# Two-layer decoder step with attention, pooling and gathered product-key expert layers

A Trainium2 kernel in raw Bass, and a series of changes to it. Each change is traced through the code, then its result is given.

The tensor, vector and scalar engines each walk the same list of pieces through their own `front`: the first part in plain order, the rest at places that `AGENDA` fixes inside the expert loops. SP walks the whole list in plain order. Tensor-engine jobs take PSUM banks 0 to 4 in the order of `psum_jobs`, and `bank_full` and `bank_emptied` pass each bank between writer and reader. In the expert loops the vector engine searches for indices, GpSimd gathers `peer_u` and `peer_v` rows into `RING`, and `product` multiplies each u row with the token's row. The scalar engine applies Gelu to the dots, `weigh` on the vector engine makes the gates, the scalar engine makes diagonals from them, and the tensor engine accumulates v rows into banks 6 and 7 (0 and 1 for the last sample task), which `add_unit` adds to `X`. Counted semaphores order the engines, and `step` with `dve_chain` orders vector instructions among themselves.

## The inputs

The reference program's inputs, by name, type and shape:

~~~text
x_prompt: float32 [1, 512, 1024]
x_sample: float32 [8, 1, 1024]
state_conv: float32 [1, 8, 2, 512]
state_win_k: float32 [1, 8, 1024, 8, 64]
state_win_v: float32 [1, 8, 1024, 8, 64]
state_pool: float32 [1, 8, 15, 1024]
norm_mix: float32 [2, 1024]
w_in_ab: float32 [1, 1024, 3072]
conv_w: float32 [1, 3, 512]
w_out_ab: float32 [1, 1024, 1024]
pool_w: float32 [1, 4, 256, 256]
pool_b: float32 [1, 4, 256]
pool_scale: float32 [1, 1024]
norm_ffn: float32 [2, 1024]
peer_wq: float32 [2, 1024, 2048]
peer_subkeys: float32 [2, 8, 2, 128, 128]
peer_u: float32 [2, 16384, 1024]
peer_v: float32 [2, 16384, 1024]
norm_final: float32 [1024]
~~~

## The kernel

This version passes the check below. Parts that the changes do not touch are left out, as marked.

~~~python
import concourse.bass as bass
from concourse import mybir
from concourse.alu_op_type import AluOpType as ALU
from contextlib import ExitStack
import math
f32 = mybir.dt.float32
u32 = mybir.dt.uint32
i32 = mybir.dt.int32
ACT = mybir.ActivationFunctionType
AX = mybir.AxisListType
P = 128
D = 1024
KD = D // P
SEQ = 512
T = SEQ // P
B = 8
L = 2
NH = 8
HD = 64
DA = NH * HD
CA = DA // P
PAST = 1024
PH = 8
HC = 2 * PH
NK = 128
NE = NK * NK
TOP = 16
EPS = 1e-6
NEG = -1e30
LOWEST = -3.0e38
POOL_W = (2, 4, 8, 16)
NG = len(POOL_W)
GW = D // NG
PS = max(POOL_W) - 1
WC = P
NW = 3
BT = T // 2
BN = BT * P
HT_N = BN + B
NB = 5
ACC_BANK = 6
U_SLOTS = 5
V_SLOTS = 8
DIAGS = 4
SETS = 4
PAIRS = TOP // 2
LOW = PH * B
SAMPLE_ROWS = 65
LOC = (P, P, SAMPLE_ROWS)
TASKS = T * PH + 1
NORMS = ((1, 2, 0), (1, 2, 0), (3, 4), (3, 4), (1, 2), (1, 2), (3, 4, 0), (3, 4, 0), (1,), (2,), (3,), (4,), (0,))
FINAL = 8
def has_sample(l, b):
    return (l, b) in ((0, 0), (1, 1))
def pieces(l, b):
    out = []
    e = 4 * l + 2 * b
    def norm(e):
        out.extend([(("squares", e), 2), (("normed", e), 2)])
    def transposed(e):
        for j in range(BT):
            for half in range(2):
                out.append((("hT", e, j, half), 1))
        if has_sample(l, b):
            out.append((("hT", e, "s", 0), 1))
    norm(e)
    if (l, b) == (0, 0):
# ... lines 68 to 74 left out
        for j in range(BT):
            out.append((("kn", b, j), 1))
        out.append((("own",), 1))
        for kind in ("attend", -1), ("exp", 0), ("count", 0):
            out.append(((kind[0], b, kind[1]), 1))
        gated = [("p", b, kind, c) for kind in "cxb" for c in range(CA)]
        for m in range(BT * NH + 1):
            out.append((("attend", b, m), 0.9))
            out.append((("exp", b, m + 1), 0.9))
            if m < 8:
                out.append((gated[m], 2.8))
                out.append((("qrep", m), 1))
            elif m == 8:
                out.append((("tails", b), 1))
                out.append((("weights",), 1))
            else:
                if m < 13:
                    out.append((gated[m - 1], 2.8))
                out.append((("so", m - 9), 1))
            out.append((("count", b, m + 1), 0.9))
        out.append((("gathered",), 1))
        for c in range(KD):
            out.append((("wo", b, c), 2.8))
        for half in range(2):
            for j in range(BT):
                out.append((("wt", b, j, half), 1))
            if b == 0:
                out.append((("wt", b, "s", half), 1))
    elif l == 0:
        transposed(e)
        for kind in "qk":
# ... lines 106 to 109 left out
        for j in range(BT):
            out.append((("kn", b, j), 1))
        for kind in ("attend", -1), ("exp", 0), ("count", 0):
            out.append(((kind[0], b, kind[1]), 1))
        gated = [("p", b, kind, c) for kind in "cxb" for c in range(CA)]
        for m in range(BT * NH + 1):
            out.append((("attend", b, m), 0.9))
            out.append((("exp", b, m + 1), 0.9))
            if m < 12:
                out.append((gated[m], 2.8))
            out.append((("count", b, m + 1), 0.9))
        out.append((("tails", b), 1))
# ... lines 122 to 152 left out
EARLY = 4
def opening():
    todo = pieces(0, 0)
    n = [piece for piece, _ in todo].index(("sc", 0, 0, EARLY - 1)) + 1
    return [piece for piece, _ in todo[:n]], todo[n:]
AHEAD = TOP // 2
HALF = TOP // 2
def searched_at(task):
    return (task - 1) * TOP - AHEAD
def agenda():
    found = {}
    def spread(todo, start, end):
        scale = (end - start) / sum(n for _, n in todo)
        at = float(start)
        for piece, n in todo:
            found.setdefault(math.floor(at), []).append(piece)
            at += n * scale
# ... lines 170 to 182 left out
AGENDA = agenda()
def closing():
    found = {}
    for t in range(T - 1):
        found[TASKS + (t + 1) * PH, 6] = [("squares", FINAL + t)]
        found[TASKS + (t + 1) * PH, 10] = [("normed", FINAL + t)]
    found[L * TASKS - 1, 8] = [("squares", FINAL + T - 1)]
    return found
CLOSING = closing()
def is_sample(tau):
    return tau % TASKS == T * PH
def steps(tau):
    return PAIRS if is_sample(tau) else TOP
def first(tau):
    return tau * TOP - tau // TASKS * (TOP - PAIRS)
def places(tau, k):
    n = TOP // steps(tau)
    return range(k * n, (k + 1) * n)
def jobs_of(piece):
    kind = piece[0]
    if kind in ("hT", "p", "v", "kn", "wo", "wt", "skT", "pp", "pps", "pl", "q", "sc"):
        return [piece]
    if kind == "small":
        return [("conv_state",), ("conv_w",)]
    if kind == "own":
        return [("kns",), ("qns",)]
    if kind == "tails":
        return [("us",)] if piece[1] == 0 else [("utail",)]
    if kind == "attend":
        b, m = piece[1:]
        out = []
        if m + 1 < BT * NH:
            out.append(("s", b, m + 1))
        if 0 <= m < BT * NH:
            out.append(("pT", b, m))
        if m >= 1 and (m - 1) % NH == NH - 1:
            out.append(("yT", b, (m - 1) // NH))
        return out
    if kind in ("qrep", "so"):
        return [piece]
    if kind == "weights":
        return [("ssT",), ("spT",)]
    return []
def all_pieces():
    return [piece for l in range(L) for b in range(2) for piece, _ in pieces(l, b)]
def chunk_list():
    return [piece for piece in all_pieces() if piece[0] in ("p", "v", "wo", "q")]
def psum_jobs():
    names = [job for piece in all_pieces() for job in jobs_of(piece)]
    return {name: (i % NB, i // NB) for i, name in enumerate(names)}
def build(nc, x_prompt, x_sample, state_conv, state_win_k, state_win_v, state_pool, norm_mix, w_in_ab,
          conv_w, w_out_ab, pool_w, pool_b, pool_scale, norm_ffn, peer_wq, peer_subkeys, peer_u, peer_v,
          norm_final, y_prompt, y_sample, conv_prompt, conv_sample, win_k_prompt, win_k_sample,
          win_v_prompt, win_v_sample, pool_prompt, pool_sample):
    JOBS = psum_jobs()
    ctx = ExitStack()
    with ctx:
        def sb(name, shape, dt=f32):
            return ctx.enter_context(nc.sbuf_tensor(name, shape, dt))
        def sem(name):
            return ctx.enter_context(nc.semaphore(name))
        X = sb("X", [P, T + 1, D])
        H = sb("H", [P, (T + 1) * D])
        Hv = H[:, :].rearrange("p (s d) -> p s d", d=D)
        HT = sb("HT", [P, KD, HT_N])
        SC = sb("SC", [P, T * HC * NK + 2 * NK])
        RING = sb("RING", [P, (U_SLOTS + V_SLOTS) * D])
        WCH = sb("WCH", [P, NW, KD, WC])
        KT = sb("KT", [P, CA, SEQ])
        VN = sb("VN", [P, T, DA])
        YT = sb("YT", [P, KD, HT_N])
        SKT = sb("SKT", [P, HC, NK])
        G = sb("G", [P, D])
        hrep = sb("hrep", [P, D])
        ident = sb("ident", [P, P])
        COUNT = sb("COUNT", [P, T, P])
        MASKED = sb("MASKED", [P, T, P])
        POOL_CUR = sb("POOL_CUR", [P, NG, P])
        POOL_PREV = sb("POOL_PREV", [P, NG, P])
        POOL_FIRST = sb("POOL_FIRST", [P, NG, P])
        POOL_STATE_M = sb("POOL_STATE_M", [P, NG, B])
        POOL_NEW_M = sb("POOL_NEW_M", [P, NG, B])
# ... lines 265 to 279 left out
        W = sb("W", [P, 4 * 2 * NK])
# ... lines 281 to 287 left out
        ci = sb("ci", [P, TOP], u32)
        cij = sb("cij", [P, 2, TOP], u32)
        cijf = sb("cijf", [P, 2, TOP])
        picked = sb("picked", [P, 2, TOP])
        cs = sb("cs", [P, SETS, TOP])
        ncs = sb("ncs", [P, SETS])
        idx = sb("idx", [P, SETS, TOP], u32)
        ex = sb("ex", [P, SETS, TOP])
        exsum = sb("exsum", [P, SETS])
        rsum = sb("rsum", [P, 2])
        dots = sb("dots", [P, SETS, TOP])
        act_h = sb("act_h", [P, SETS, TOP])
        gate = sb("gate", [P, SETS, TOP])
        u_rows = RING[:, 0:U_SLOTS * D].rearrange("p (s d) -> p s d", d=D)
        v_rows = RING[:, U_SLOTS * D:].rearrange("p (s d) -> p s d", d=D)
        KV = 3 * DA
        kv = RING[:, 0:2 * KV].rearrange("p (a t n) -> p a t n", a=2, t=3)
        prod = RING[:, 2 * KV:3 * KV]
        masked = (RING[:, 3 * KV:3 * KV + DA], prod[:, 0:DA])
        o = 3 * KV + DA
        sk_nat0 = RING[:, o:o + HC * P].rearrange("p (h d) -> p h d", h=HC)
        o += HC * P
        q_s, k_s, v_s, unew = (RING[:, o + n * DA:o + (n + 1) * DA] for n in range(4))
        o += 4 * DA
        conv_rows = RING[0:3 * CA, o:o + P]
# ... lines 313 to 318 left out
        UW = BN + 2
# ... lines 320 to 324 left out
        Y = SC[:, o:o + 2 * DA].rearrange("p (a n) -> p a n", a=2)
        S = H[:, 3 * D:4 * D].rearrange("p (a n) -> p a n", a=2)
        PT = H[:, 4 * D:5 * D].rearrange("p (a n) -> p a n", a=2)
# ... lines 328 to 346 left out
        POOL_STEPS = 8 + 5 * NG
        o += 2 * DA
        S_all = SC[:, o:o + 3 * B * NH].rearrange("p (t b h) -> p t b h", t=3, b=B)
        o += 3 * B * NH
        SP_ = SC[:, o:o + 2 * P + SAMPLE_ROWS]
        o += 2 * P + SAMPLE_ROWS
        SPT = SC[:, o:o + 3 * B * NH].rearrange("p (t n) -> p t n", t=3)
        assert o + 3 * B * NH <= T * HC * NK
        CHUNKS = chunk_list()
        PSUM = ctx.enter_context(nc.psum_tensor("PSUM", [P, 8, 512], f32))
        bank_full = [sem(f"bank_full{b}") for b in range(NB)]
        bank_emptied = [sem(f"bank_emptied{b}") for b in range(NB)]
        x_loaded = sem("x_loaded")
        x2_loaded = sem("x2_loaded")
        g_loaded = sem("g_loaded")
        small_loaded = sem("small_loaded")
        sk_loaded = sem("sk_loaded")
        w_loaded = [sem(f"w_loaded{n}") for n in range(NW)]
        kv_loaded = [sem(f"kv_loaded{n}") for n in range(2)]
        pool_loaded = sem("pool_loaded")
        sample_moved = [sem(f"sample_moved{n}") for n in range(2)]
# ... lines 368 to 380 left out
        rows_normed = sem("rows_normed")
        kv_cleared = sem("kv_cleared")
        max_ready = sem("max_ready")
        exp_ready = sem("exp_ready")
# ... lines 385 to 405 left out
        def bank(name):
            return PSUM[:, JOBS[name][0], :]
        def wait_full(eng, name):
            b, use = JOBS[name]
            eng.wait_ge(bank_full[b], use + 1)
        def emptied(ins, name):
            ins.then_inc(bank_emptied[JOBS[name][0]], 1)
        def wait_emptied(eng, name):
            b, use = JOBS[name]
            eng.wait_ge(bank_emptied[b], use + 1)
        def task(l, i, h):
            return l * TASKS + i * PH + h
        def sample_task(l):
            return l * TASKS + T * PH
        def unit(l, n):
            return l * (T + 1) + n
        def rows_by(e, n=None):
            return sum(len(slots) for slots in NORMS[:e]) + (len(NORMS[e]) if n is None else n)
        def wait_chunk(eng, piece):
            n = CHUNKS.index(piece)
            eng.wait_ge(w_loaded[n % NW], 16 * (n // NW + 1))
            return WCH[:, n % NW, :, :]
        block = ctx.enter_context(nc.Block())
        @block.sync
        def _(sp):
            stores = [0]
            def store(out, src):
                stores[0] += 16
                sp.dma_start(out, src).then_inc(stored, 16)
            def load_chunk(n):
                piece = CHUNKS[n]
                if piece[0] == "p":
                    src = w_in_ab[0, "bcxqk".index(piece[2]) * CA + piece[3]]
                elif piece[0] == "v":
                    src = w_in_ab[0, 5 * CA + piece[2]]
                elif piece[0] == "wo":
                    src = w_out_ab[0, piece[2]]
                else:
                    src = peer_wq[piece[1], piece[3]]
                sp.dma_start(WCH[:, n % NW, :, :], src).then_inc(w_loaded[n % NW], 16)
            def load_norm(e):
                if e:
                    sp.wait_ge(rows_normed, rows_by(e - 1))
                src = norm_final.unsqueeze(0) if e == FINAL else (norm_ffn if e % 2 else norm_mix)[e // 4:e // 4 + 1, :]
                sp.dma_start(G[:], src.to_broadcast([P, D])).then_inc(g_loaded, 16)
            def load_kv(n):
                b, a = n % B, n % 2
                cache, own = (state_win_k, k_s) if n < B else (state_win_v, v_s)
                if n >= 2:
                    if n - 2 < B:
                        sp.wait_ge(k_scored, n - 1)
                    else:
                        wait_full(sp, ("so", n - 2 - B))
                sp.dma_start(kv[:, a, 0, :], cache[0, b, PAST - P:PAST, :]).then_inc(kv_loaded[a], 16)
                sp.dma_start(kv[:, a, 1, :], cache[0, b, PAST - 4 * P:PAST, :].rearrange("(r s) n -> r s n", s=4)[:, 0, :]).then_inc(kv_loaded[a], 16)
                sp.dma_start(kv[0:64, a, 2, :], cache[0, b, :, :].rearrange("(r s) n -> r s n", s=16)[:, 0, :]).then_inc(kv_loaded[a], 16)
                sp.dma_start(kv[64:65, a, 2, :], own[b:b + 1, :]).then_inc(kv_loaded[a], 16)
            def front(piece):
                kind = piece[0]
                if piece in CHUNKS and CHUNKS.index(piece) + NW < len(CHUNKS):
                    wait_full(sp, piece)
                    load_chunk(CHUNKS.index(piece) + NW)
                if kind == "normed":
                    load_norm(piece[1] + 1)
                if kind == "v" and piece[2] == CA - 1:
                    for c in range(CA):
                        wait_emptied(sp, ("v", piece[1], c))
                    for t in range(BT * piece[1], BT * piece[1] + BT):
                        store(win_v_prompt[0, t * P:(t + 1) * P, :], VN[:, t, :])
                if kind == "kn":
                    t = piece[1] * BT + piece[2]
                    wait_emptied(sp, piece)
                    sp.dma_start(win_k_prompt[0, t * P:(t + 1) * P, :], Y[:, t % 2, :]).then_inc(kstage_stored[t % 2], 16)
                if kind == "own":
                    wait_emptied(sp, ("kns",))
                    for c in range(CA):
                        wait_emptied(sp, ("v", 0, c))
                    sp.wait_ge(kv_cleared, 1)
                    load_kv(0)
                    load_kv(1)
                if kind == "qrep":
                    load_kv(piece[1] + 2)
                if kind == "so" and piece[1] + 2 < B:
                    load_kv(B + piece[1] + 2)
                if piece == ("tails", 0):
                    wait_emptied(sp, ("us",))
                    for out, src in ((win_k_sample[0, :, PAST - 1, :], k_s), (win_v_sample[0, :, PAST - 1, :], v_s),
                                     (conv_sample[0, :, 1, :], unew)):
                        sp.dma_start(out, src[0:B, :]).then_inc(own_stored, 16)
                if piece == ("tails", 1):
                    wait_emptied(sp, ("utail",))
                    sp.dma_start(conv_prompt[0, 0, :, :], utail[0:2, :]).then_inc(tail_stored, 16)
                if kind == "sc" and has_sample(*piece[1:3]) and piece[3] % 2 == 1:
                    h = piece[3] // 2
                    wait_emptied(sp, piece)
                    for at in (0, LOW):
                        sp.dma_start(sc64[at + h * B:at + (h + 1) * B, :], sc_s[0:B, h % 2, :, :].rearrange("p c k -> p (c k)")).then_inc(sample_moved[h % 2], 16)
                if kind == "scored" and has_sample(*piece[1:3]):
                    for h in range(2 * PH):
                        sp.dma_start(hrep[h * B:(h + 1) * B, :], Hv[0:B, 0, :]).then_inc(hrep_moved, 16)
                if piece == ("squares", 4):
                    wait_emptied(sp, ("yT", 1, BT - 1))
                    wait_full(sp, ("q", 0, 1, HC - 1))
                    sp.wait_ge(stored, stores[0])
                    sp.dma_start(sk_nat1, peer_subkeys[1]).then_inc(sk_loaded, 16)
                    sp.dma_start(poolw, pool_w[0]).then_inc(pool_loaded, 16)
                    sp.dma_start(pscale, pool_scale[0:1, :].to_broadcast([P, D])).then_inc(pool_loaded, 16)
                    sp.dma_start(pbias, pool_b.rearrange("o g n -> o (g n)").to_broadcast([P, D])).then_inc(pool_loaded, 16)
                if piece == ("squares", 6):
                    wait_full(sp, ("q", 1, 0, HC - 1))
                    sp.dma_start(pstate[0:B * PS, :], state_pool[0].rearrange("b j n -> (b j) n")).then_inc(state_loaded, 16)
                if piece == ("normed", 6):
                    sp.dma_start(pool_prompt[0, 0, :, :], Hv[P - PS:P, T, :]).then_inc(pool_stored, 16)
                    sp.dma_start(pool_sample[0, :, PS - 1, :], Hv[0:B, 0, :]).then_inc(pool_stored, 16)
            for t in range(BT):
                sp.dma_start(X[:, t + 1, :], x_prompt[0, t * P:(t + 1) * P, :]).then_inc(x_loaded, 16)
            sp.wait_ge(consts, 1)
            sp.dma_start(X[0:B, 0, :], x_sample.rearrange("b s d -> (b s) d")).then_inc(x_loaded, 16)
            load_norm(0)
            for n in range(NW):
                load_chunk(n)
            sp.dma_start(conv_rows, conv_w[0].rearrange("i (c p) -> (i c) p", p=P)).then_inc(small_loaded, 16)
            sp.dma_start(conv_st_rows, state_conv[0].rearrange("b j n -> (b j) n")).then_inc(small_loaded, 16)
            sp.dma_start(sk_nat0, peer_subkeys[0]).then_inc(sk_loaded, 16)
            for t in range(BT, T):
                sp.dma_start(X[:, t + 1, :], x_prompt[0, t * P:(t + 1) * P, :]).then_inc(x2_loaded, 16)
            store(conv_sample[0, :, 0, :], state_conv[0, :, 1, :])
            store(pool_sample[0, :, 0:PS - 1, :], state_pool[0, :, 1:PS, :])
            for piece in all_pieces():
                front(piece)
            for t in range(T):
                sp.wait_ge(rows_normed, rows_by(FINAL + t))
                store(y_prompt[0, t * P:(t + 1) * P, :], Hv[:, t + 1, :])
            sp.wait_ge(rows_normed, rows_by(FINAL + T))
            store(y_sample.rearrange("b s d -> (b s) d"), Hv[0:B, 0, :])
            sp.wait_ge(stored, stores[0])
            sp.wait_ge(pool_stored, 32)
# ... lines 543 to 548 left out
        def _(pool):
            made = [0]
            def step(ins):
                made[0] += 1
                ins.then_inc(pool_consts, 1)
                pool.wait_ge(pool_consts, made[0])
            def keep(ap, base, cm, pattern, fill=0.0, op=ALU.is_ge):
                step(nc.gpsimd.affine_select(out=ap, in_=ap, compare_op=op, fill=fill, base=base,
                                             pattern=pattern, channel_multiplier=cm))
# ... lines 558 to 578 left out
            for src, out in ((state_win_k, win_k_sample), (state_win_v, win_v_sample)):
                for b in range(B):
# ... lines 581 to 586 left out
                    n += 1
            def gather(rows, slots, table, landed, tau, k):
                use = first(tau) + k
                at = pidx[:, k:k + 1] if is_sample(tau) else idx[:, tau % SETS, k:k + 1]
                pool.indirect_dma_start(
                    rows[:, use % slots, :], None, table.rearrange("l e d -> (l e) d"),
                    bass.IndirectOffsetOnAxis(ap=at, axis=0),
                ).then_inc(landed[use % slots], 16)
            def gather_u(tau, k):
                pool.wait_ge(u_freed, first(tau) + k + 1)
                gather(u_rows, U_SLOTS, peer_u, u_landed, tau, k)
            def gather_v(tau, k):
                if k % 2 == 0:
                    pool.wait_ge(v_freed, first(tau) + k + 2)
                gather(v_rows, V_SLOTS, peer_v, v_landed, tau, k)
            pool.wait_ge(idx_ready, 1)
# ... lines 603 to 609 left out
                    if follows and place in [places(tau + 1, k)[0] for k in range(steps(tau + 1))]:
                        gather_u(tau + 1, place * steps(tau + 1) // TOP)
                    if place in [places(tau, k)[-1] for k in range(steps(tau))]:
                        gather_v(tau, place * steps(tau) // TOP)
        @block.tensor
        def _(pe):
            opened = []
            def open_bank(name):
                b, use = JOBS[name]
                assert len(opened) == use * NB + b, name
                opened.append(name)
                if use:
                    pe.wait_ge(bank_emptied[b], use)
                return PSUM[:, b, :]
            def close_bank(ins, name):
                ins.then_inc(bank_full[JOBS[name][0]], 1)
            def transposes(name, width, pieces):
                out = open_bank(name)
                for n, src in enumerate(pieces):
                    rows, cols = src.shape
                    last = nc.tensor.transpose(out[0:cols, n * width:n * width + rows], src, ident[0:rows, 0:rows])
                close_bank(last, name)
            def chunks(row, n=4):
                return [row[:, c * P:(c + 1) * P] for c in range(n)]
            def wait_rows(l, b, e):
                for j in range(BT):
                    for half in range(2):
                        wait_emptied(pe, ("hT", e, j, half))
                if has_sample(l, b):
                    wait_emptied(pe, ("hT", e, "s", 0))
            def across(piece, width, rows=HT):
                w = wait_chunk(pe, piece)
                out = open_bank(piece)
                for k in range(KD):
                    last = nc.tensor.matmul(out[:, 0:width], w[:, k, :], rows[:, k, 0:width],
                                            start=(k == 0), stop=(k == KD - 1))
                close_bank(last, piece)
            def along(piece, rows, tiles, sample):
                w = wait_chunk(pe, piece)
                out = open_bank(piece)
# ... lines 650 to 655 left out
            def scores(b, m):
                j, h = divmod(m, NH)
                t = b * BT + j
                lo = HD * (h % 2)
                out = open_bank(("s", b, m))
                close_bank(nc.tensor.matmul(out[:, 0:(t + 1) * P], qT[lo:lo + HD, h // 2, j * P:(j + 1) * P],
                                            KT[lo:lo + HD, h // 2, 0:(t + 1) * P], start=True, stop=True), ("s", b, m))
# ... lines 663 to 683 left out
            def gather_heads(b):
                wait_emptied(pe, ("so", b))
                for c in range(CA):
                    last = nc.tensor.matmul(PSUM[:, 6, c * B + b:c * B + b + 1],
                                            masked[b % 2][0:NH, c * P:(c + 1) * P], ones[0:NH, :], start=True, stop=True)
                last.then_inc(sy_done, 1)
            def sample_query(b):
                if b == 0:
                    wait_emptied(pe, ("qns",))
                    pe.wait_ge(consts, 3)
                out = open_bank(("qrep", b))
                close_bank(nc.tensor.matmul(out[:, :], sel[0:B, b, :], q_s[0:B, :], start=True, stop=True), ("qrep", b))
# ... lines 696 to 708 left out
            def sample_output(b):
                if b == 0:
                    wait_emptied(pe, ("spT",))
                pe.wait_ge(kv_loaded[b % 2], 64 * (B // 2 + b // 2 + 1))
                out = open_bank(("so", b))
                for c in range(3):
# ... lines 715 to 760 left out
            def front(piece):
# ... lines 762 to 852 left out
                if kind == "sc":
# ... lines 854 to 860 left out
                    close_bank(last, piece)
            def accumulate(k, tau, n, out_n, opens, closes, bank0=ACC_BANK):
                use = first(tau) + k
                pe.wait_ge(v_landed[use % V_SLOTS], 16 * (use // V_SLOTS + 1))
                pe.wait_ge(diag_ready, use + 1)
                for half in range(2):
                    last = nc.tensor.matmul(PSUM[0:out_n, bank0 + half, :], diag[0:n, k % DIAGS, 0:out_n],
# ... lines 868 to 871 left out
            def tile_unit(l, i):
                if unit(l, i):
                    pe.wait_ge(acc_added, unit(l, i))
                for h in range(PH):
                    for k in range(TOP):
                        accumulate(k, task(l, i, h), P, P, h == 0, h == PH - 1)
                        for piece in AGENDA.get(task(l, i, h) * TOP + k, ()):
                            front(piece)
# ... lines 880 to 901 left out
        def _(act):
            def copy_out(name, out, src, scale=1.0):
                wait_full(act, name)
                emptied(nc.scalar.activation(out, src, ACT.Copy, scale=scale), name)
            def wide(name, n=4, width=P):
                return bank(name)[:, 0:n * width].rearrange("p (c n) -> p c n", c=n)
            def two_tiles(piece, n=P):
                return bank(piece)[:, 0:BT * n].rearrange("p (t n) -> p t n", t=BT)
# ... lines 910 to 919 left out
            def exponentials(b, m):
                w = (b * BT + m // NH + 1) * P
                act.wait_ge(max_ready, b * BT * NH + m + 1)
                nc.scalar.activation(S[:, m % 2, 0:w], S[:, m % 2, 0:w], ACT.Exp,
                                     bias=negm[:, m % 2:m % 2 + 1]).then_inc(exp_ready, 1)
# ... lines 925 to 986 left out
            def gates(par, tau):
                act.wait_ge(cs_ready, tau + 1)
                nc.scalar.activation(ex[:, par, :], cs[:, par, :], ACT.Exp, bias=ncs[:, par:par + 1],
                                     accum_out=exsum[:, par:par + 1]).then_inc(gates_exp, 1)
            def activate(tau, half):
                n = steps(tau) // 2
                part = slice(half * n, (half + 1) * n)
                act.wait_ge(u_freed, first(tau) + (half + 1) * n + U_SLOTS)
                nc.scalar.activation(act_h[:, tau % SETS, part], dots[:, tau % SETS, part], ACT.Gelu).then_inc(gelu_done, 1)
            def diagonal(tau, k):
                if 2 * k % steps(tau) == 0:
                    act.wait_ge(gate_ready, 2 * tau + 2 * k // steps(tau) + 1)
                selector, n = (sel_b[:], B) if is_sample(tau) else (ident[:], P)
                act.wait_ge(v_freed, first(tau) + k + 1 + V_SLOTS - DIAGS)
                nc.scalar.activation(diag[:, k % DIAGS, 0:n], selector, ACT.Copy,
                                     scale=gate[:, tau % SETS, k:k + 1]).then_inc(diag_ready, 1)
            def between(tau, place):
                if place == 1:
                    activate(tau, 1)
                    if tau + 1 < L * TASKS:
                        gates((tau + 1) % SETS, tau + 1)
                for piece in CLOSING.get((tau, place), ()):
                    front(piece)
                if place == 9 and tau + 1 < L * TASKS:
                    activate(tau + 1, 0)
                if tau or place:
                    for piece in AGENDA.get(tau * TOP + place - 1, ()):
                        front(piece)
# ... lines 1015 to 1028 left out
        def _(dve):
            chain = {"n": 0}
            def step(ins):
                chain["n"] += 1
                ins.then_inc(dve_chain, 1)
                dve.wait_ge(dve_chain, chain["n"])
            V = nc.vector
            def squares(e):
# ... lines 1037 to 1042 left out
                dve.wait_ge(dve_chain, chain["n"])
                V.tensor_scalar(ss[:], ss[:], 1.0 / D, EPS, ALU.mult, ALU.add).then_inc(squares_ready, 1)
            def normed_rows(e):
                dve.wait_ge(root_ready, e + 1)
# ... lines 1047 to 1055 left out
            step(V.memset(sc64[:], 0.0))
            V.memset(RING[:, 0:2 * KV], 0.0).then_inc(kv_cleared, 1)
            dve.wait_ge(pool_consts, 8)
            t0 = S[:, 0, :].rearrange("p (a b) -> p a b", a=T)
# ... lines 1060 to 1089 left out
            def sample_placed(l):
                for n in range(2):
                    dve.wait_ge(sample_moved[n], 16 * PH * (l + 1))
# ... lines 1093 to 1149 left out
            def counted(b, m):
                j, h = divmod(m, NH)
                t = b * BT + j
                n = (t + 1) * P
                dve.wait_ge(exp_ready, b * BT * NH + m + 1)
                V.tensor_tensor_reduce(out=S[:, m % 2, 0:n], in0=S[:, m % 2, 0:n],
                                       in1=COUNT[:, T - 1 - t:T, :].rearrange("p a b -> p (a b)"), scale=1.0, scalar=0.0,
                                       op0=ALU.mult, op1=ALU.add, accum_out=den[:, t % 2, h:h + 1]).then_inc(probs_ready, 1)
            def attention_normed(t):
                dve.wait_ge(probs_ready, (t + 1) * NH)
# ... lines 1160 to 1165 left out
            def attend(b, m):
                if m + 1 < BT * NH:
                    masked_scores(b, m + 1)
                if m >= 1 and (m - 1) % NH == NH - 1:
                    attention_normed(b * BT + (m - 1) // NH)
            def sample_scored(b):
                dve.wait_ge(kv_loaded[b % 2], 64 * (b // 2 + 1))
                wait_full(dve, ("qrep", b))
                if b:
# ... lines 1175 to 1178 left out
                V.tensor_reduce(S_all[:, :, b, :], prod.rearrange("p (t h d) -> p t h d", t=3, h=NH), AX.X,
                                ALU.add).then_inc(k_scored, 1)
            def sample_weights():
                R = B * NH
                NS = 2 * P + SAMPLE_ROWS
# ... lines 1184 to 1205 left out
            def sample_gathered():
                dve.wait_ge(sy_done, B)
                V.tensor_copy(YT[:, CA:2 * CA, BN:HT_N],
                              PSUM[:, 6, 0:CA * B].rearrange("p (c b) -> p c b", c=CA)).then_inc(sy_moved, 1)
            def projected(b, j, half):
                piece = ("wt", b, j, half)
# ... lines 1212 to 1240 left out
            def front(piece):
                kind = piece[0]
                if kind == "squares":
                    if piece[1] == 2:
                        dve.wait_ge(x2_loaded, 16 * BT)
                    if piece[1] == 3:
                        dve.wait_ge(tail_stored, 16)
                    if piece[1] == 7:
                        dve.wait_ge(pool_stored, 32)
                    squares(piece[1])
                if kind == "normed":
                    normed_rows(piece[1])
                    if piece[1] == 0:
                        pool_matrices()
                if kind == "small":
                    conv_consts()
                if kind == "p" and piece[2] == "x":
                    conv_input(piece[1], piece[3])
                if kind == "p" and piece[2] == "b":
                    convolved(piece[1], piece[3])
                if kind == "attend":
                    attend(*piece[1:])
                if kind == "count" and piece[2] < BT * NH:
                    counted(*piece[1:])
                if kind == "qrep":
                    sample_scored(piece[1])
                if kind == "weights":
                    sample_weights()
                if kind == "so":
                    sample_output(piece[1])
                if kind == "gathered":
                    sample_gathered()
                if kind == "wt":
                    projected(*piece[1:])
                if kind == "pl":
                    pool_added(*piece[1:])
                if piece == ("mixed", 0):
                    dve.wait_ge(rows_normed, rows_by(4))
                    V.tensor_copy(prev_rows, Hv[:, BT, :]).then_inc(prev_saved, 1)
                    dve.wait_ge(prev_saved, 1)
                if kind == "sc":
                    key_scores(*piece[1:])
            def search(part, src, st, offset, paired):
                sums = cand.rearrange("p (a b) -> p a b", a=TOP)
                sc = src.rearrange("p (c k) -> p c k", c=2)
# ... lines 1286 to 1309 left out
                if part == 8:
                    V.tensor_scalar(ncs[:, st:st + 1], cs[:, st, 0:1], -1.0, None, ALU.mult).then_inc(cs_ready, 1)
                    step(V.max_index(ci[:, 8:16], cs[:, st, 8:16], candw))
                if part == 9:
# ... lines 1314 to 1320 left out
                if part == 11:
                    step(V.tensor_tensor(onehot[:], onehot[:], sif[:].unsqueeze(2).to_broadcast([P, 2, TOP, TOP]), ALU.mult))
                if part == 12:
                    step(V.tensor_reduce(picked[:], onehot[:], AX.X, ALU.add))
                    step(V.tensor_scalar(picked[:, 0, :], picked[:, 0, :], float(NK), float(offset), ALU.mult, ALU.add))
                if part == 13 and paired:
                    V.tensor_tensor(pidx[0:LOW, :], pairs(picked[:, 0, :], True), pairs(picked[:, 1, :], True), ALU.add)
                    V.tensor_tensor(pidx[LOW:P, :], pairs(picked[:, 0, :], False), pairs(picked[:, 1, :], False),
                                    ALU.add).then_inc(idx_ready, 1)
                elif part == 13:
                    V.tensor_tensor(idx[:, st, :], picked[:, 0, :], picked[:, 1, :], ALU.add).then_inc(idx_ready, 1)
            def product(tau, row, k):
                round_, s = divmod(first(tau) + k, U_SLOTS)
                dve.wait_ge(u_landed[s], 16 * (round_ + 1))
                V.tensor_tensor_reduce(out=u_rows[:, s, :], in0=u_rows[:, s, :], in1=row, scale=1.0, scalar=0.0,
                                       op0=ALU.mult, op1=ALU.add,
                                       accum_out=dots[:, tau % SETS, k:k + 1]).then_inc(u_freed, 1)
            def pairs(ap, low):
                return ap.rearrange("p (j two) -> p j two", two=2)[0:LOW, :, 0] if low else \
                    ap.rearrange("p (j two) -> p j two", two=2)[LOW:P, :, 1]
            def weigh(tau, half):
                st, n = tau % SETS, steps(tau) // 2
                part = slice(half * n, (half + 1) * n)
                if half == 0:
                    dve.wait_ge(gates_exp, tau + 1)
                    step(V.reciprocal(rsum[:, tau % 2:tau % 2 + 1], exsum[:, st:st + 1]))
                    if is_sample(tau):
                        V.tensor_copy(pex[0:LOW, :], pairs(ex[:, st, :], True))
                        step(V.tensor_copy(pex[LOW:P, :], pairs(ex[:, st, :], False)))
                weights = pex[:, part] if is_sample(tau) else ex[:, st, part]
                dve.wait_ge(gelu_done, 2 * tau + half + 1)
                V.scalar_tensor_tensor(out=gate[:, st, part], in0=weights, scalar=rsum[:, tau % 2:tau % 2 + 1],
                                       in1=act_h[:, st, part], op0=ALU.mult, op1=ALU.mult).then_inc(gate_ready, 1)
            Xf = X[:, :, :].rearrange("p s d -> p (s d)")
            def add_unit(tau, at, n=P, bank0=ACC_BANK):
                dve.wait_ge(v_freed, V_SLOTS + first(tau))
                for half in range(2):
                    row = Xf[0:n, at + half * 512:at + half * 512 + 512]
                    last = V.tensor_tensor(row, PSUM[0:n, bank0 + half, :], row, ALU.add)
                last.then_inc(acc_added, 1)
            NT = 2 * NK
            def search_step(at):
                n, part = divmod(at, TOP)
                l, place = divmod(n, TASKS)
                if n >= L * TASKS:
                    return
                if part == 0:
                    if place == T * PH:
                        sample_placed(l)
                    elif place % (BT * PH) < PH:
                        h = place % PH
                        wait_emptied(dve, ("sc", l, place // (BT * PH), 2 * h))
                        wait_emptied(dve, ("sc", l, place // (BT * PH), 2 * h + 1))
                search(part, SC[:, place * NT:(place + 1) * NT], n % SETS, l * NE, place == T * PH)
            def between(tau, k):
                if k == 2 and tau:
                    weigh(tau - 1, 1)
                if k == 10:
                    weigh(tau, 0)
                search_step((tau + 1) * TOP + k + AHEAD)
                for piece in AGENDA.get((tau - 1) * TOP + k - 1, ()):
                    front(piece)
                for piece in CLOSING.get((tau - 1, k), ()):
                    front(piece)
            def tile_unit(l, i):
                for h in range(PH):
                    tau = task(l, i, h)
                    for k in range(TOP):
                        product(tau, Hv[:, i + 1, :], k)
                        between(tau, k)
                    if h == 0 and i:
                        add_unit(tau, i * D)
                    elif h == 0 and l:
                        add_unit(tau, 0, B)
            dve.wait_ge(x_loaded, 16 * (BT + 1))
            for piece in opening()[0]:
                front(piece)
                if piece == ("sc", 0, 0, 1):
                    for j in range(4):
                        wait_emptied(dve, ("skT", 0, j))
                    dve.wait_ge(own_stored, 48)
                    dve.sem_inc(u_freed, U_SLOTS)
                if piece[0:3] == ("sc", 0, 0) and piece[3] >= 1:
                    for at in range(6 * (piece[3] - 1), 6 * piece[3] if piece[3] + 1 < EARLY else TOP):
                        search_step(at)
            for at in range(TOP, TOP + AHEAD):
                search_step(at)
            for l in range(L):
                for i in range(T):
                    tile_unit(l, i)
                tau = sample_task(l)
                dve.wait_ge(hrep_moved, 32 * PH * (l + 1))
                for k in range(PAIRS):
                    product(tau, hrep[:], k)
                    for place in places(tau, k):
                        between(tau, place)
                if l == L - 1:
                    weigh(tau, 1)
                add_unit(sample_task(l), T * D)
            dve.wait_ge(acc_added, unit(1, T))
            squares(FINAL + T - 1)
            normed_rows(FINAL + T - 1)
            add_unit(L * TASKS, 0, B, 0)
# ... lines 1424 to 1426 left out
_INS = ["x_prompt", "x_sample", "state_conv", "state_win_k", "state_win_v", "state_pool", "norm_mix", "w_in_ab",
        "conv_w", "w_out_ab", "pool_w", "pool_b", "pool_scale", "norm_ffn", "peer_wq", "peer_subkeys", "peer_u",
        "peer_v", "norm_final"]
_OUTS = [("y_prompt", (1, SEQ, D)), ("y_sample", (B, 1, D)), ("conv_prompt", (1, 1, 2, DA)),
# ... lines 1431 to 1433 left out
def kernel(**inputs):
# ... lines 1435 to 1439 left out
    for name in _INS:
# ... lines 1441 to 1450 left out
        args.append(nc.dram_tensor(f"in_{name}", a.shape, mybir.dt.from_np(a.dtype), kind="ExternalInput").ap())
    for name, shape in _OUTS:
        args.append(nc.dram_tensor(f"out_{name}", shape, f32, kind="ExternalOutput").ap())
# ... lines 1454 to 1462 left out
~~~

## The check

Each version is built for the chip and then run in the instruction-level simulator with its race detector on. The run must end, and the outputs must be finite and agree with the reference within bounds. A version can fail by a data race (a PSUM bank conflict among them), a semaphore race, a deadlock, NaN or inf, wrong values, a read of memory that it has not written, or a refusal by the build. The simulator fills memory that was never written with NaN and refuses most reads of bytes that still belong to an earlier tile.

## Change 1, to the kernel above

~~~diff
--- before.py
+++ after.py
@@ -39,6 +39,7 @@
 HT_N = BN + B
 NB = 5
 ACC_BANK = 6
+ROW_BANK = 4
 U_SLOTS = 5
 V_SLOTS = 8
 DIAGS = 4
@@ -229,7 +230,14 @@
     return [piece for piece in all_pieces() if piece[0] in ("p", "v", "wo", "q")]
 def psum_jobs():
     names = [job for piece in all_pieces() for job in jobs_of(piece)]
-    return {name: (i % NB, i // NB) for i, name in enumerate(names)}
+    cut = names.index(("hT", 3, 0, 0))
+    uses, jobs = [0] * NB, {}
+    at = -1
+    for i, name in enumerate(names):
+        at = (at + 1) % (NB if i < cut else NB - 1)
+        jobs[name] = (at, uses[at])
+        uses[at] += 1
+    return jobs
 def build(nc, x_prompt, x_sample, state_conv, state_win_k, state_win_v, state_pool, norm_mix, w_in_ab,
           conv_w, w_out_ab, pool_w, pool_b, pool_scale, norm_ffn, peer_wq, peer_subkeys, peer_u, peer_v,
           norm_final, y_prompt, y_sample, conv_prompt, conv_sample, win_k_prompt, win_k_sample,
@@ -354,6 +362,7 @@
         assert o + 3 * B * NH <= T * HC * NK
         CHUNKS = chunk_list()
         PSUM = ctx.enter_context(nc.psum_tensor("PSUM", [P, 8, 512], f32))
+        row = PSUM[:, ROW_BANK:ROW_BANK + 2, :].rearrange("p a n -> p (a n)")
         bank_full = [sem(f"bank_full{b}") for b in range(NB)]
         bank_emptied = [sem(f"bank_emptied{b}") for b in range(NB)]
         x_loaded = sem("x_loaded")
@@ -616,7 +625,7 @@
             opened = []
             def open_bank(name):
                 b, use = JOBS[name]
-                assert len(opened) == use * NB + b, name
+                assert use == sum(JOBS[other][0] == b for other in opened), name
                 opened.append(name)
                 if use:
                     pe.wait_ge(bank_emptied[b], use)
@@ -1355,8 +1364,8 @@
             def add_unit(tau, at, n=P, bank0=ACC_BANK):
                 dve.wait_ge(v_freed, V_SLOTS + first(tau))
                 for half in range(2):
-                    row = Xf[0:n, at + half * 512:at + half * 512 + 512]
-                    last = V.tensor_tensor(row, PSUM[0:n, bank0 + half, :], row, ALU.add)
+                    rows = Xf[0:n, at + half * 512:at + half * 512 + 512]
+                    last = V.tensor_tensor(rows, PSUM[0:n, bank0 + half, :], rows, ALU.add)
                 last.then_inc(acc_added, 1)
             NT = 2 * NK
             def search_step(at):
@@ -1383,10 +1392,15 @@
                 for piece in CLOSING.get((tau - 1, k), ()):
                     front(piece)
             def tile_unit(l, i):
+                source = Hv[:, i + 1, :]
+                if l or i >= BT:
+                    wait_emptied(dve, [name for name in JOBS if JOBS[name][0] == ROW_BANK][-1])
+                    step(V.tensor_copy(row, source))
+                    source = row
                 for h in range(PH):
                     tau = task(l, i, h)
                     for k in range(TOP):
-                        product(tau, Hv[:, i + 1, :], k)
+                        product(tau, source, k)
                         between(tau, k)
                     if h == 0 and i:
                         add_unit(tau, i * D)
@@ -1410,8 +1424,9 @@
                     tile_unit(l, i)
                 tau = sample_task(l)
                 dve.wait_ge(hrep_moved, 32 * PH * (l + 1))
+                step(V.tensor_copy(row, hrep[:]))
                 for k in range(PAIRS):
-                    product(tau, hrep[:], k)
+                    product(tau, row, k)
                     for place in places(tau, k):
                         between(tau, place)
                 if l == L - 1:
~~~

The change takes PSUM bank 4 out of the job rotation from `("hT", 3, 0, 0)` on, and copies the row that `product` multiplies into `row`, over banks 4 and 5, for later tiles and sample tasks. Two things are to be checked: whether every earlier `product` has finished reading `row` before `tensor_copy` rewrites it, and whether the last `ROW_BANK` job is emptied before the first copy.

`row` is read by every `product` of a tile with `l or i >= BT`, and the sample task rewrites it with `step(V.tensor_copy(row, hrep[:]))`. For l = 1 the sample task is 65, after task 64. In task 64, `search_step` computes n = 66 from k = 8 on and returns. `CLOSING` has no entry for task 63, and the agenda is spent: `sample_placed(1)`, at task 63, already waits for the moves behind the last `sc` pieces. The last `step` is therefore the reciprocal of `weigh(tau, 0)` at k = 10.

Products 11 to 15 follow. The `u_landed` wait of product 15 reaches back five products, to k = 10, and `hrep_moved` counts only SP's copies. The Trainium skill's VectorE page says the drain between two DVE ops is no data-visibility fence. The copy overwrites `row` with five reads unordered.

From the cut on, jobs take `(at + 1) % 4`, so bank 4 gets none. The first copy waits for `bank_emptied[4]` to count every earlier use. That place holds; the first is a data race.

Verdict: it fails with a data race.

Result: the version failed with a data race.

~~~text
RaceCondition: Single-core race (core 0)
WRITE(PSUM) without proper synchronization with prior op READ(PSUM) which is DVE instruction #4557, but this WRITE is only synchronized with DVE instructions through #4547.
Prior Instruction I-25684 : DVE TENSOR_TENSOR_REDUCE wait:S[u_landed1]>=3312 out=[dt.float32@RING_set+1024:[[13312, 128], [1, 1024]], dt.float32@dots_set+15:[[64, 128], [1, 1]]] in=[dt.float32@RING_set+1024:[[13312, 128], [1, 1024]], dt.float32@PSUM_set+2048:[[4096, 128], [1, 1024]], 0, 1] isa_opcode=174 verify=True op_name=TENSOR_TENSOR_REDUCE rd1_en=True subdim=0 shape=CustomDveShape.TTSS imm2=0.0 row=1 perf_max=0 stateful=False 
Current Instruction I-25686 : DVE TensorCopy wait:S[hrep_moved]>=512 out=[dt.float32@PSUM_set+2048:[[4096, 128], [1, 1024]]] in=[dt.float32@hrep_set:[[1024, 128], [1, 1024]]]  update:S[dve_chain]++1
~~~

## Change 2, to the kernel above

~~~diff
--- before.py
+++ after.py
@@ -83,15 +83,16 @@
             out.append((("exp", b, m + 1), 0.9))
             if m < 8:
                 out.append((gated[m], 2.8))
+            elif 8 < m < 13:
+                out.append((gated[m - 1], 2.8))
+            out.append((("count", b, m + 1), 0.9))
+            if m < 8:
                 out.append((("qrep", m), 1))
             elif m == 8:
                 out.append((("tails", b), 1))
                 out.append((("weights",), 1))
             else:
-                if m < 13:
-                    out.append((gated[m - 1], 2.8))
                 out.append((("so", m - 9), 1))
-            out.append((("count", b, m + 1), 0.9))
         out.append((("gathered",), 1))
         for c in range(KD):
             out.append((("wo", b, c), 2.8))
~~~

The change reorders the attention loop of `pieces(0, 0)` so that each `count` piece comes before the `qrep`, `tails`, `weights` or `so` pieces of its round. Two things are to be checked: whether `counted` can get its `exp_ready` count without work that now follows it, and whether the `kv` reloads and the later `sample_scored` and `sample_output` steps still find their semaphores in order.

`counted(0, m + 1)` waits for `exp_ready` to reach m + 2, which `exponentials(0, m + 1)` raises on the scalar engine. Its piece `("exp", b, m + 1)` still stands ahead of the count, directly behind `("attend", b, m)`. Nothing that moved behind the count feeds it: the loop for l = 0, b = 1 runs `attend`, `exp`, a gated piece and `count` through the same functions, with no `qrep`, `weights` or `so` in its rounds. `jobs_of` returns an empty list for a count, so PSUM banks and uses keep their numbers. The gated pieces keep their order, so `CHUNKS` does too.

SP's `front` has no case for a count, so its loads run in the old order. `load_kv(m + 2)` waits for `k_scored` at m + 1, raised by `sample_scored(m)`, whose waits ahead of its `if b:` are on `kv_loaded` and the `qrep` bank. From `("so", n)` on, reloads wait for that job to be full. Neither wait is held by the count in front, since its `exp_ready` needs nothing from the steps that moved behind it. `counted` writes `S` inside `H`, while `kv` and `prod` lie in `RING` and `S_all` in `SC`, so the exchanged steps share none of these bytes.

Verdict: it passes the check.

Result: the version passed the check.

## Change 3, to the kernel above

~~~diff
--- before.py
+++ after.py
@@ -294,7 +294,7 @@
         idx = sb("idx", [P, SETS, TOP], u32)
         ex = sb("ex", [P, SETS, TOP])
         exsum = sb("exsum", [P, SETS])
-        rsum = sb("rsum", [P, 2])
+        rsum = sb("rsum", [P, 1])
         dots = sb("dots", [P, SETS, TOP])
         act_h = sb("act_h", [P, SETS, TOP])
         gate = sb("gate", [P, SETS, TOP])
@@ -1343,13 +1343,13 @@
                 part = slice(half * n, (half + 1) * n)
                 if half == 0:
                     dve.wait_ge(gates_exp, tau + 1)
-                    step(V.reciprocal(rsum[:, tau % 2:tau % 2 + 1], exsum[:, st:st + 1]))
+                    step(V.reciprocal(rsum[:], exsum[:, st:st + 1]))
                     if is_sample(tau):
                         V.tensor_copy(pex[0:LOW, :], pairs(ex[:, st, :], True))
                         step(V.tensor_copy(pex[LOW:P, :], pairs(ex[:, st, :], False)))
                 weights = pex[:, part] if is_sample(tau) else ex[:, st, part]
                 dve.wait_ge(gelu_done, 2 * tau + half + 1)
-                V.scalar_tensor_tensor(out=gate[:, st, part], in0=weights, scalar=rsum[:, tau % 2:tau % 2 + 1],
+                V.scalar_tensor_tensor(out=gate[:, st, part], in0=weights, scalar=rsum[:],
                                        in1=act_h[:, st, part], op0=ALU.mult, op1=ALU.mult).then_inc(gate_ready, 1)
             Xf = X[:, :, :].rearrange("p s d -> p (s d)")
             def add_unit(tau, at, n=P, bank0=ACC_BANK):
~~~

The change shrinks `rsum` from two columns, chosen by `tau % 2`, to one column that all tasks share. Two things are to be checked: whether `weigh(tau - 1, 1)` has finished reading `rsum` before the reciprocal in `weigh(tau, 0)` overwrites it, and whether both halves of each task, sample tasks included, read the reciprocal of their own `exsum`.

`weigh(tau - 1, 1)` reads `rsum` at place 2 and `weigh(tau, 0)` rewrites it at place 10. Up to task 64, `search_step` runs parts 11 and 12 at places 3 and 4, and their `step` calls wait for all vector work so far. In task 65, the last sample task, n is 66 or more and `search_step` returns. `CLOSING` has nothing for task 64.

Between the two lie products 2 to 5. Product 5 waits for a gather that needed `u_freed` at `first(65) + 6`, which covers product 0, while the read follows product 1. The reciprocal's own wait, `gates_exp` at `tau + 1`, is met by `gates` for task 65, issued at place 1 of task 64 behind waits that reach no further than task 64's last product. No wait covers the read, so the write races with it. By the Trainium skill's VectorE page one intervening DVE op removed the stale reads that it measured, but those were reads after writes, and the four products in between are no wait on this read.

For the values, task tau's reciprocal comes at place 10, its second half at place 2 of the next task or after the loop. Program order gives both halves their own sum.

Verdict: it fails with a data race.

Result: the version failed with a data race.

~~~text
RaceCondition: Single-core race (core 0)
WRITE(rsum) without proper synchronization with prior op READ(rsum) which is DVE instruction #4556, but this WRITE is only synchronized with DVE instructions through #4553.
Prior Instruction I-25671 : DVE TensorScalarPtr wait:S[gelu_done]>=130 out=[dt.float32@gate_set+8:[[64, 128], [1, 8]]] in=[dt.float32@ex_set+8:[[64, 128], [1, 8]], dt.float32@rsum_set:[[1, 128], [1, 1]], dt.float32@act_h_set+8:[[64, 128], [1, 8]]] op0=AluOpType.mult reverse0=False op1=AluOpType.mult reverse1=False apply_transpose=False is_tensor_scalar_addr=False is_scalar_tensor_tensor=True is_tensor_tensor_scan=False negate_second_output=False  update:S[gate_ready]++1
[cut]
~~~
